# A change to a kernel

A Trainium2 kernel in Tile. Each change is traced through the code before it is run; then its result is given, and at the end why.

## The inputs

From the reference program:

~~~python
D_MODEL = 1024
BATCH = 1
SEQ = 256
DEPTH = 4
DEC_BATCH = 1
DEC_SEQ = 64
PAST_LEN = 256
CHUNK = 64
N_MIXERS = 3
N_RET = (DEPTH + 2) // 3
N_POOL = (DEPTH + 1) // 3
N_ATT = DEPTH // 3
D_FF = 2816
EPS = 1e-6
RET_HEADS = 4
RET_DK = D_MODEL // RET_HEADS
RET_DV = 2 * D_MODEL // RET_HEADS
ROPE_BASE = 10000.0
POOL_WINDOWS = (2, 4, 8, 16)
POOL_GROUPS = 4
POOL_GC = D_MODEL // POOL_GROUPS
POOL_BUF = 15
ATT_HEADS = 16
ATT_HD = D_MODEL // ATT_HEADS
LEFT_CHUNKS = 8
BAND_ROWS = LEFT_CHUNKS * CHUNK
REL_MIN = -(CHUNK - 1)
REL_MAX = 256
REL_SIZE = REL_MAX - REL_MIN + 1
NEG_INF = -1e30
kernel_name = 'hybrid_streaming_encoder_step'
F32 = jnp.float32
_drawn_inputs = setup_inputs
def setup_inputs(seed: int = 0) -> dict:
    key = jax.random.key(seed)
    ks = jax.random.split(key, 26)
    def nrm(k, shape, scale):
        return jax.random.normal(k, shape, F32) * scale
    wc = min(BAND_ROWS, PAST_LEN)
    d = D_MODEL
    return {
        'x_prompt': nrm(ks[0], (BATCH, SEQ, d), 1.0),
        'x_sample': nrm(ks[1], (DEC_BATCH, DEC_SEQ, d), 1.0),
        'c_prompt': nrm(ks[2], (BATCH, d), 1.0),
        'c_sample': nrm(ks[3], (DEC_BATCH, d), 1.0),
        'state_ret': nrm(ks[4], (N_RET, DEC_BATCH, RET_HEADS, RET_DK, RET_DV), 0.5),
        'state_pool': nrm(ks[5], (N_POOL, DEC_BATCH, POOL_BUF, d), 1.0),
        'cache_att_k': nrm(ks[6], (N_ATT, DEC_BATCH, wc, ATT_HEADS, ATT_HD), 1.0),
        'cache_att_v': nrm(ks[7], (N_ATT, DEC_BATCH, wc, ATT_HEADS, ATT_HD), 1.0),
        'norm_g': 1.0 + nrm(ks[8], (DEPTH, 3, d), 0.02),
        'ada_w': nrm(ks[9], (DEPTH, d, 9 * d), 0.5 * d ** -0.5),
        'ada_b': nrm(ks[10], (DEPTH, 9 * d), 0.02),
        'ffn1_w_in': nrm(ks[11], (DEPTH, d, 2 * D_FF), d ** -0.5),
        'ffn1_w_out': nrm(ks[12], (DEPTH, D_FF, d), D_FF ** -0.5),
        'ffn2_w_in': nrm(ks[13], (DEPTH, d, 2 * D_FF), d ** -0.5),
        'ffn2_w_out': nrm(ks[14], (DEPTH, D_FF, d), D_FF ** -0.5),
        'ret_w_in': nrm(ks[15], (N_RET, d, 6 * d), d ** -0.5),
        'ret_w_out': nrm(ks[16], (N_RET, 2 * d, d), (2 * d) ** -0.5),
        'ret_gn_g': 1.0 + nrm(ks[17], (N_RET, RET_HEADS, RET_DV), 0.02),
        'pool_w': nrm(ks[18], (N_POOL, POOL_GROUPS, POOL_GC, POOL_GC), POOL_GC ** -0.5),
        'pool_b': nrm(ks[19], (N_POOL, d), 0.02),
        'pool_scale': 1.0 + nrm(ks[20], (N_POOL, d), 0.02),
        'att_w_qkv': nrm(ks[21], (N_ATT, d, 3 * d), d ** -0.5),
        'att_w_o': nrm(ks[22], (N_ATT, d, d), d ** -0.5),
        'att_q_g': 1.0 + nrm(ks[23], (N_ATT, ATT_HD), 0.02),
        'att_k_g': 1.0 + nrm(ks[24], (N_ATT, ATT_HD), 0.02),
        'att_rel_bias': nrm(ks[25], (N_ATT, ATT_HEADS, REL_SIZE), 0.5),
    }
def setup_inputs(seed=0):
    import zlib
    import numpy as np
    out = dict(_drawn_inputs(seed))
    spreads = {}
    factors = {'cache_att_k': 2.8, 'ret_gn_g': 8.0, 'pool_b': 4.746, 'pool_scale': 8.0, 'att_q_g': 8.0}
    for name, (base, spread) in spreads.items():
        noise = np.random.default_rng([zlib.crc32(name.encode()), seed]).standard_normal(out[name].shape)
        drawn = base * np.exp(spread * noise) if base else spread * noise
        out[name] = __import__('jax').numpy.asarray(drawn.astype(out[name].dtype))
    for name, factor in factors.items():
        out[name] = (out[name] * factor).astype(out[name].dtype)
    return out
~~~

## The kernel

This version passes the check below. Parts that the changes do not touch are left out, as marked.

~~~python
# ... lines 1 to 3 stand in the diff
import concourse.bass as bass
import concourse.tile as tile
from concourse import mybir
from concourse._compat import with_exitstack
F32 = mybir.dt.float32
F32R = mybir.dt.float32r
I32 = mybir.dt.int32
AF = mybir.ActivationFunctionType
ALU = mybir.AluOpType
AX = mybir.AxisListType
PSUM = bass.MemoryType.PSUM
P = 128
D = 1024
KT = D // P
NP_, NS = 256, 64
NT = NP_ + NS
SEQS = ((0, NP_), (NP_, NT))
TOKT = ((0, 128), (128, 256), (256, 320))
NB = NT + 2
NPOOL = NB + 16
DEPTH = 4
# ... lines 25 to 27 left out
RH, RDK, RDV = 4, 256, 512
WINDOWS = (2, 4, 8, 16)
NBUF = 15
NPAIR = 8
HD = 64
REL_MIN, REL_MAX = -63, 256
NEG = -1e30
GAMMA = [1.0 - 2.0 ** (-5.0 - h) for h in range(RH)]
# ... lines 36 to 41 stand in the diff
def sub_tiles(kind, layer):
    j = layer // 3
    out = []
    if kind in ("ffn1", "ffn2"):
        wi, wo = kind + "_w_in", kind + "_w_out"
        for m in range(FT):
            for kt in range(KT):
                out.append((wi, layer, kt, m * P))
                out.append((wi, layer, kt, DFF + m * P))
        for m in range(KT):
            for kt in range(FT):
                out.append((wo, layer, kt, m * P))
    elif kind == "ret":
        for h in range(RH):
            for base, n, w in ((0, 2, RDK), (D, 2, RDK), (2 * D, 4, RDV), (4 * D, 4, RDV)):
                for m in range(n):
                    for kt in range(KT):
                        out.append(("ret_w_in", j, kt, base + h * w + m * P))
        for ms in (range(0, 4), range(4, 8)):
            for kts in (range(0, 12), range(12, 16)):
                for m in ms:
                    for kt in kts:
                        out.append(("ret_w_out", j, kt, m * P))
    elif kind == "pool":
        for g in range(4):
            for m in range(2):
# ... lines 68 to 83 stand in the diff
        starts.append(n)
        n += len(sub_tiles(kind, layer)) // 8
# ... lines 86 to 109 stand in the diff
    def add(self, name, a):
        a = np.asarray(a, np.float32).reshape(P, -1)
        self.at[name] = (self.n, self.n + a.shape[1])
        self.parts.append(a)
        self.n += a.shape[1]
def constants():
    c = Consts()
    c.add("ident", np.eye(P))
    blk = np.zeros((P, 2))
    blk[:64, 0] = 1.0
# ... lines 120 to 125 stand in the diff
    c.add("cos", np.cos(ang.astype(np.float64)))
    c.add("sin", np.sin(ang.astype(np.float64)))
    g = np.array(GAMMA)[None, :, None]
    j = np.arange(P)[:, None, None]
    i = np.arange(256)[None, None, :]
    dec = np.where(i >= j, g ** np.maximum(i - j, 0), 0.0) / 16.0
    c.add("dec", dec)
    kd = np.stack([g[:, :, 0] ** (255 - np.arange(P)[:, None]), g[:, :, 0] ** (127 - np.arange(P)[:, None]),
                   g[:, :, 0] ** np.maximum(63 - np.arange(P)[:, None], 0)], axis=2) / 16.0
    c.add("kdec", kd)
    c.add("qdec", np.broadcast_to(g ** (np.arange(NS) + 1.0)[None, None, :], (P, RH, NS)))
# ... lines 137 to 155 stand in the diff
        self.next_load = 0
        self.split_t = {}
        self.chunk, self.pos = -1, 8
        for _ in range(NRAW):
            self.load()
    def load(self):
        if self.next_load >= len(self.units):
            return
        u = self.units[self.next_load]
        self.next_load += 1
        t = self.k.raw.tile([P, 1024], F32, tag="raw", name="raw")
        src = self.k.wmain[u[1]] if u[0] == "m" else self.k.wada[u[1], u[2]]
        self.nc.sync.dma_start(out=t, in_=src)
        self.loaded.append((u, t))
    def take(self, u):
        got, t = self.loaded.popleft()
        assert got == u, (got, u)
        return t
    def split(self, c):
        if c >= self.total:
            return
        t = self.take(("m", c))
        hi = self.k.split.tile([P, 1024], F32R, tag="hi", name="hi")
        lo = self.k.split.tile([P, 1024], F32R, tag="lo", name="lo")
        self.nc.scalar.activation(out=hi, in_=t, func=AF.Copy)
        self.nc.vector.tensor_tensor(out=lo, in0=t, in1=hi.bitcast(F32), op=ALU.subtract)
        self.load()
        self.split_t[c] = (hi, lo)
    def next_tile(self):
        if self.pos == 8:
# ... lines 186 to 196 stand in the diff
        return hi[:, s], lo[:, s]
class Kernel:
    def __init__(self, ctx, tc, a, subs):
# ... lines 200 to 236 stand in the diff
        self.acc = one.tile([P, 384], F32, tag="acc", name="acc")
        self.cpad = one.tile([P, KT, 32], F32, tag="cpad", name="cpad")
        nc.vector.memset(self.rx, 1.0)
        nc.vector.memset(self.acc, 0.0)
        nc.vector.memset(self.cpad, 0.0)
        self.modv = {}
        self.ada_ps = None
    def mm3(self, out, hi, lo, xh, xl, start, stop):
        t = self.nc.tensor
        t.matmul(out=out, lhsT=hi, rhs=xh, start=start, stop=False)
        t.matmul(out=out, lhsT=hi, rhs=xl, start=False, stop=False)
        t.matmul(out=out, lhsT=lo, rhs=xh, start=False, stop=stop)
    def wide_t(self, name, dt=F32):
        return self.wide.tile([P, NB], dt, tag="w", name=name)
    def parts(self, src):
        hi, lo = self.wide_t("ph", F32R), self.wide_t("pl", F32R)
        self.nc.scalar.activation(out=hi[:, 0:NT], in_=src, func=AF.Copy)
        self.nc.vector.tensor_tensor(out=lo[:, 0:NT], in0=src, in1=hi[:, 0:NT].bitcast(F32), op=ALU.subtract)
        return hi, lo
    def rsqrt(self, m, n):
        v = self.nc.vector
        y = self.small.tile([P, n], F32, tag=f"y{n}", name="y")
        hm = self.small.tile([P, n], F32, tag=f"hm{n}", name="hm")
        t = self.small.tile([P, n], F32, tag=f"nt{n}", name="nt")
        v.tensor_scalar(out=y.bitcast(I32), in0=m.bitcast(I32), scalar1=-0.5, scalar2=1597463007.0,
                        op0=ALU.mult, op1=ALU.add)
        v.tensor_scalar(out=hm, in0=m, scalar1=-0.5, scalar2=None, op0=ALU.mult)
        for _ in range(3):
            v.tensor_tensor(out=t, in0=y, in1=hm, op=ALU.mult)
# ... lines 266 to 313 stand in the diff
            nc.scalar.activation(out=self.xh[:, t, b:e], in_=self.x[:, t, b:e], func=AF.Copy, scale=g[:, t, s:s + 1])
# ... lines 315 to 320 stand in the diff
            sq = self.wide_t("sq")
            nc.scalar.activation(out=sq[:, 0:NT], in_=self.x[:, t, :], func=AF.Square)
            nc.vector.tensor_tensor(out=self.acc[:, 0:NT], in0=self.acc[:, 0:NT], in1=sq[:, 0:NT], op=ALU.add)
    def shift_columns(self, n):
        nc = self.nc
        b = self.modv[3 * n]
        nc.scalar.activation(out=self.xh[:, :, NT:NB], in_=b, func=AF.Copy)
        nc.vector.tensor_tensor(out=self.xl[:, :, NT:NB], in0=b, in1=self.xh[:, :, NT:NB].bitcast(F32), op=ALU.subtract)
    def begin(self):
        nc = self.nc
        st = {}
        def stat():
            ps = self.wk.tile([P, 512], F32, tag="wk", name="stat")
            for k in range(3):
                nc.tensor.matmul(out=ps[:, k:k + 1], lhsT=self.acc[:, P * k:P * k + P], rhs=self.ones,
                                 start=True, stop=True)
            m = self.small.tile([P, 3], F32, tag="m3", name="m3")
            nc.vector.tensor_scalar(out=m, in0=ps[:, 0:3], scalar1=1.0 / D, scalar2=EPS, op0=ALU.mult, op1=ALU.add)
            st["y"] = self.rsqrt(m, 3)
        def spread():
            y = st["y"]
            ps = self.wk.tile([P, 512], F32, tag="wk", name="rps")
            for k, (b, e) in enumerate(TOKT):
# ... lines 344 to 350 stand in the diff
        for s, (b, e) in enumerate(SEQS):
            nc.vector.scalar_tensor_tensor(out=self.x[:, m, b:e], in0=ps[:, b:e], scalar=g[:, m, s:s + 1],
                                           in1=self.x[:, m, b:e], op0=ALU.mult, op1=ALU.add)
        self.after_residual(n, m)
    def after_residual(self, n, m):
        if n + 1 < len(self.subs):
            self.operand(n + 1, m)
        else:
            self.nc.scalar.dma_start(out=self.a["yt"][:, m], in_=self.x[:, m])
    def project(self, ps, ncol=NB):
        for kt in range(KT):
            hi, lo = self.stream.next_tile()
# ... lines 363 to 372 left out
    def ffn(self, n):
        nc = self.nc
        hid = []
        def evac(pg, pu):
            tg = self.normed(pg, "tg")
            self.shifted(tg, AF.Silu)
            tu = self.normed(pu, "tu")
            for s, (b, e) in enumerate(SEQS):
                nc.vector.scalar_tensor_tensor(out=tu[:, b:e], in0=tu[:, b:e], scalar=tu[:, NT + s:NT + s + 1],
                                               in1=tg[:, b:e], op0=ALU.add, op1=ALU.mult)
            hid.append(self.parts(tu[:, 0:NT]))
        self.begin()
        for m in range(FT):
            pg = self.mm.tile([P, 512], F32, tag="mm", name="pg")
            pu = self.mm.tile([P, 512], F32, tag="mm", name="pu")
            for kt in range(KT):
# ... lines 389 to 403 stand in the diff
    def retention(self, n, layer):
        nc, a, j = self.nc, self.a, layer // 3
        with self.tc.tile_pool(name=f"ret{n}", bufs=2) as rp:
            y1 = [None] * (4 * RH)
            self.begin()
            for h in range(RH):
                self.retention_head(rp, j, h, y1)
# ... lines 411 to 422 stand in the diff
            return self.wk.tile([P, 512], F32, tag="wk", name="wk")
        def linear(ps, dst):
            dst.append(self.shifted(self.normed(ps, "lin")))
        def gated(ps):
            g.append(self.shifted(self.normed(ps, "gate"), AF.Silu))
        def rotate(z):
            z0, z1 = (t[:, 0:NT] for t in z)
            r0, r1 = self.wide_t("r0")[:, 0:NT], self.wide_t("r1")[:, 0:NT]
            v_ = nc.vector.tensor_tensor
            v_(out=r0, in0=z0, in1=self.cos, op=ALU.mult)
            v_(out=r1, in0=z1, in1=self.sin, op=ALU.mult)
            v_(out=r0, in0=r0, in1=r1, op=ALU.subtract)
            v_(out=z0, in0=z0, in1=self.sin, op=ALU.mult)
            v_(out=z1, in0=z1, in1=self.cos, op=ALU.mult)
            v_(out=r1, in0=z0, in1=z1, op=ALU.add)
            z[:] = [r0, r1]
        def k_rows(ts):
            ps = wk()
            for i, t in enumerate(ts):
                b, e = TOKT[t]
                for d in range(2):
                    nc.tensor.transpose(out=ps[0:e - b, 256 * i + P * d:256 * i + P * d + P], in_=k[d][:, b:e],
                                        identity=self.ident)
            for i, t in enumerate(ts):
                r = TOKT[t][1] - TOKT[t][0]
                nc.scalar.activation(out=kd[0:r, t, :], in_=ps[0:r, 256 * i:256 * i + 256], func=AF.Copy,
                                     scale=self.kdec[0:r, h, t:t + 1])
        def v_rows(t):
            b, e = TOKT[t]
            ps = wk()
            for i in range(4):
                nc.tensor.transpose(out=ps[0:e - b, P * i:P * i + P], in_=v[i][:, b:e], identity=self.ident)
            nc.scalar.activation(out=vt[0:e - b, t, :], in_=ps[0:e - b, :], func=AF.Copy)
        def scores():
# ... lines 457 to 467 left out
        def attend(t):
# ... lines 469 to 472 left out
            pairs = (((sd[:, 0:128], vt[:, 0]),), ((sd[:, 128:256], vt[:, 0]), (sd[:, 256:384], vt[:, 1])),
# ... lines 474 to 480 left out
        def group_norm():
# ... lines 482 to 492 left out
        def gate(i):
            ps = wk()
            for t, (b, e) in enumerate(TOKT):
                nc.tensor.transpose(out=ps[:, b:e], in_=on[t][0:e - b, P * i:P * i + P],
                                    identity=self.ident[0:e - b, 0:e - b])
            c = 16 * j + 4 * h + i
            y = self.wide_t("y")[:, 0:NT]
            nc.vector.scalar_tensor_tensor(out=y, in0=ps[:, 0:NT], scalar=self.vecs[:, c:c + 1], in1=g[i][:, 0:NT],
                                           op0=ALU.mult, op1=ALU.mult)
            y1[4 * h + i] = self.parts(y)
        def state_prompt(d):
            ps = wk()
            for t in range(2):
                nc.tensor.matmul(out=ps, lhsT=kd[:, t, P * d:P * d + P], rhs=vt[:, t], start=t == 0, stop=t == 1)
            st = rp.tile([P, RDV], F32, tag="st", name="st")
            nc.scalar.activation(out=st, in_=ps, func=AF.Copy)
            nc.gpsimd.dma_start(out=a["ret_p"][j, h, d], in_=st)
        def state_sample(d):
            ps = wk()
            nc.tensor.matmul(out=ps, lhsT=kd[0:NS, 2, P * d:P * d + P], rhs=vt[0:NS, 2], start=True, stop=True)
            st = rp.tile([P, RDV], F32, tag="st", name="st")
            nc.vector.scalar_tensor_tensor(out=st, in0=s0[:, d], scalar=float(GAMMA[h] ** 64), in1=ps,
                                           op0=ALU.mult, op1=ALU.add)
            nc.gpsimd.dma_start(out=a["ret_s"][j, h, d], in_=st)
# ... lines 517 to 538 stand in the diff
            ps = {}
            for kts in (range(0, early), range(early, nk)):
                for m in ms:
                    if kts.start == 0:
                        ps[m] = self.mm.tile([P, 512], F32, tag="mm", name="po")
                    for kt in kts:
                        hi, lo = self.stream.next_tile()
                        if not started:
                            started = True
                            if n + 1 < len(self.subs):
# ... lines 549 to 555 left out
    def pooling(self, n, layer):
        nc, a = self.nc, self.a
        nc_ = nc.vector
        with self.tc.tile_pool(name=f"pool{n}", bufs=3) as pp:
# ... lines 560 to 567 left out
            add = pp.tile([P, KT, 2], F32, tag="add", name="add", bufs=1)
# ... lines 569 to 573 left out
            for m in range(KT):
                ps.append(self.mm.tile([P, 512], F32, tag="mm", name="pm"))
                for kt in range(2):
                    hi, lo = self.stream.next_tile()
# ... lines 578 to 594 left out
    def pool_tile(self, pp, n, m, ps, gain, add):
        nc = self.nc
        tt = nc.vector.tensor_tensor
# ... lines 598 to 600 left out
        tt(out=t, in0=ps[m][:, 0:NPOOL], in1=self.rx, op=ALU.mult)
# ... lines 602 to 607 left out
        cur, done = ext, 0
        for i in range(g + 1):
            w = pp.tile([P, width], F32, tag=f"win{i % 2}", name="win")
            lo, sh = done + (1 << i), 1 << i
            tt(out=w[:, lo:], in0=cur[:, lo:], in1=cur[:, lo - sh:width - sh], op=ALU.add)
            cur, done = w, lo
        tt(out=cur[:, NBUF:NBUF + 16], in0=cur[:, NBUF:NBUF + 16], in1=self.cnt[:, g, :], op=ALU.mult)
        for s, (eb, ee, b, e) in enumerate(ends):
            nc.vector.scalar_tensor_tensor(out=t[:, b:e], in0=cur[:, eb:ee], scalar=1.0 / WINDOWS[g], in1=ext[:, eb:ee],
                                           op0=ALU.mult, op1=ALU.subtract)
        for s, (b, e) in enumerate(SEQS):
            nc.scalar.activation(out=t[:, b:e], in_=t[:, b:e], func=AF.Identity, scale=gain[:, m, s:s + 1],
                                 bias=add[:, m, s:s + 1])
        tt(out=self.x[:, m, :], in0=self.x[:, m, :], in1=t[:, 0:NT], op=ALU.add)
        self.after_residual(n, m)
    def attention(self, n, layer):
        nc, a = self.nc, self.a
# ... lines 625 to 649 stand in the diff
            t = self.shifted(self.normed(ps, name))
            z[name] = t[:, 0:NT]
            if name == "v":
                nc.gpsimd.dma_start(out=a["v_o"][hp], in_=t[:, 0:NT])
            else:
                sq = self.wide_t("sq")
                nc.scalar.activation(out=sq[:, 0:NT], in_=t[:, 0:NT], func=AF.Square)
                z[name + "2"] = sq
        def stats():
# ... lines 659 to 670 left out
        def v_rows():
            ps = wk()
            for t, (b, e) in enumerate(TOKT):
                nc.tensor.transpose(out=ps[0:e - b, P * t:P * t + P], in_=z["v"][:, b:e], identity=self.ident)
            nc.scalar.activation(out=vt[:, 0:2].rearrange("p a b -> p (a b)"), in_=ps[:, 0:256], func=AF.Copy)
            nc.scalar.activation(out=vt[0:NS, 2], in_=ps[0:NS, 256:384], func=AF.Copy)
        def keys():
# ... lines 678 to 703 left out
        def prompt_scores():
            q, k = z["q"], z["kq"]
            parts = []
# ... lines 707 to 716 left out
        def sample_scores():
# ... lines 718 to 728 left out
        def turn(e):
            ps = wk()
            src = [pr[:, c:min(c + P, 1088)] for c in range(384 * e, min(384 * e + 384, 1088), P)]
            for i, p in enumerate(src):
                r = p.shape[1]
                nc.tensor.transpose(out=ps[0:r, P * i:P * i + P], in_=p, identity=self.ident)
            if e < 2:
                nc.scalar.activation(out=pt[e], in_=ps[:, 0:384], func=AF.Copy)
            else:
                nc.scalar.activation(out=pt[e][:, 0:256], in_=ps[:, 0:256], func=AF.Copy)
                nc.scalar.activation(out=pt[e][0:NS, 256:384], in_=ps[0:NS, 256:384], func=AF.Copy)
        def values():
            ps = wk()
            for e in range(2):
                r = slice(64 * e, 64 * e + 64)
                s = pt[2].rearrange("p (t x) -> p t x", t=3)[:, :, 64 * e:64 * e + 64]
                for out, pairs in ((ps[r, 0:128], ((vt[:, 0, r], pt[e][:, 0:128]),)),
                                   (ps[r, 128:256], ((vt[:, 0, r], pt[e][:, 128:256]), (vt[:, 1, r], pt[e][:, 256:384]))),
                                   (ps[r, 256:320], ((cv[:, 0, r], s[:, 0]), (cv[:, 1, r], s[:, 1]),
                                                     (vt[0:NS, 2, r], s[0:NS, 2])))):
# ... lines 749 to 774 stand in the diff
        elif kind == "ret":
            k.retention(n, layer)
        elif kind == "pool":
            k.pooling(n, layer)
        else:
            k.attention(n, layer)
@with_exitstack
def kernel_body(ctx, tc, a, subs=SUBS):
    with tc.manual_schedule():
        build(ctx, tc, a, subs)
def feature_major(v, n):
    return np.ascontiguousarray(np.asarray(v).reshape(n, KT, P).transpose(2, 0, 1))
def lay_out(inputs, subs=SUBS):
    i = {k: np.asarray(v) for k, v in inputs.items()}
    f = np.float32
    tiles = [t for kind, layer in subs for t in sub_tiles(kind, layer)]
    wmain = np.empty((len(tiles) // 8, P, 8, P), f)
    for n, (w, j, kt, col) in enumerate(tiles):
# ... lines 793 to 806 stand in the diff
    fs = fb[0:NS, :, 0:NT].reshape(NS, NPAIR, 2, NT)
    qg, kg = i["att_q_g"][0], i["att_k_g"][0]
    vecs = np.concatenate([
        feature_major(i["ret_gn_g"].reshape(4, D), 4).reshape(P, 32),
        feature_major(i["pool_b"], 1).reshape(P, KT),
        feature_major(i["pool_scale"], 1).reshape(P, KT),
        np.tile(qg, 2)[:, None], np.tile(kg, 2)[:, None], np.tile(qg, 2)[:, None], np.tile(kg, 2)[:, None],
    ], axis=1)
    return {
# ... lines 816 to 824 stand in the diff
        "ckt": i["cache_att_k"][0, 0].reshape(NP_, NPAIR, P).transpose(2, 1, 0),
        "cv": i["cache_att_v"][0, 0].reshape(2, P, D).transpose(1, 0, 2),
        "fb": fb.reshape(P, NPAIR, 2, 384),
        "fs": fs.transpose(2, 0, 1, 3).reshape(P, NPAIR, NT),
    }
OUTS = {
    "yt": (P, KT, NT),
    "ret_p": (2, RH, 2, P, RDV),
    "ret_s": (2, RH, 2, P, RDV),
    "pool_o": (P, KT, 2, NBUF),
# ... lines 835 to 837 left out
def kernel(**inputs):
# ... lines 839 to 846 left out
    for name, shape in OUTS.items():
# ... lines 848 to 851 left out
    got = {name: np.asarray(r[f"out_{name}"]) for name in OUTS}
# ... lines 853 to 861 left out
~~~

## The check

Each version is built for the chip and then run in the instruction-level simulator with its race detector on. The run must end, and the outputs must be finite and agree with the reference within bounds. A version can fail by a data race, a semaphore race, a deadlock, NaN or inf, wrong values, a read of memory that it has not written, or a refusal by the build. The simulator fills memory that was never written with NaN and refuses most reads of bytes that still belong to an earlier tile. Tile gives a tile its slot at its first write; tiles of one tag take their slots in the order in which the code first writes them, while other ready work may be reordered; a deadlock over slots is found when the kernel is built. The race detector takes semaphore waits and drains, with what follows from them, as order. Queue order serves between TensorE's matmuls and transposes, except in the row-tile case below; on another engine it does not order a compute instruction's write after an earlier compute instruction's read, whatever the distance. It also counts as data races, when nothing orders them, two engines on one PSUM bank and 32-partition quadrant, reads included; two matmuls from different row tiles of one tiling mode into one bank and quadrant; and two Pool instructions in which different Q7 cores both read or both write the same 16 partitions, the cores being counted from each operand's start partition. A wait on an engine's compute instruction covers its earlier compute instructions. Most reads of SBUF or PSUM bytes last written under another tensor's name are refused, padding included.

## Change 1, to the kernel above

~~~diff
--- before.py
+++ after.py
@@ -1,3 +1,4 @@
+import heapq
 from collections import deque
 from contextlib import ExitStack
 import numpy as np
@@ -36,6 +37,8 @@
 SUBS = []
 for _i in range(DEPTH):
     SUBS += [("ffn1", _i), (("ret", "pool", "att")[_i % 3], _i), ("ffn2", _i)]
+ROOM_IN = {"ffn": 0.17, "ret": 0.1, "poo": 0.0, "att": 0.0}
+ROOM_OUT = {"ffn": 0.45, "ret": 0.45, "poo": 0.0, "att": 0.3}
 AHEAD = 3
 NRAW = 6
 NSPLIT = AHEAD + 1
@@ -68,16 +71,22 @@
                 for kt in range(2):
                     out.append(("pool_w", (j, g), kt, m * P))
     else:
-        for hp in range(NPAIR):
-            for base in (0, D, 2 * D):
+        for hp, part in att_columns():
+            for base in ((0, D), (2 * D,))[part]:
                 for kt in range(KT):
                     out.append(("att_w_qkv", j, kt, base + hp * P))
         for ms in (range(0, 4), range(4, 8)):
-            for kts in (range(0, 7), range(7, 8)):
+            for kts in (range(0, 6), range(6, 8)):
                 for m in ms:
                     for kt in kts:
                         out.append(("att_w_o", j, kt, m * P))
     return out
+def att_columns():
+    late = (NPAIR - 3, NPAIR - 2, NPAIR - 1)
+    out = []
+    for hp in range(NPAIR):
+        out += [(hp, 0)] if hp in late else [(hp, 0), (hp, 1)]
+    return out + [(hp, 1) for hp in late]
 def chunk_starts(subs):
     starts, n = [], 0
     for kind, layer in subs:
@@ -86,24 +95,37 @@
     return starts, n
 def ada_plan(subs):
     starts, total = chunk_starts(subs)
-    due = {}
-    for n in range(len(subs)):
-        kind = subs[n][0]
+    due, room = {}, [0.0] * total
+    for n, (kind, layer) in enumerate(subs):
         w_in = {"ffn1": 44, "ffn2": 44, "ret": 48, "att": 24, "pool": 0}[kind]
         due[3 * n + 2] = starts[n] + w_in
         if n + 1 < len(subs):
             due[3 * n + 3] = starts[n] + w_in
             due[3 * n + 4] = starts[n] + w_in
-    order = [v for v in sorted(due)]
+        size = len(sub_tiles(kind, layer)) // 8
+        for c in range(size):
+            room[starts[n] + c] = (ROOM_IN if c < w_in else ROOM_OUT)[kind[:3]]
+    order = sorted(due)
+    got = np.concatenate([[0.0], np.cumsum(room)])
     plan = {}
+    on_pe, done = [], 0
+    for v in order:
+        if got[due[v] - 2] >= done + KT:
+            for t in range(KT):
+                done += 1
+                c = max(1, int(np.searchsorted(got, done - 1e-6)) - 1)
+                plan.setdefault(c, []).append(("d", v, t))
+        else:
+            on_pe.append(v)
     at = 2.0
-    for i, v in enumerate(order):
-        rest = min((due[u] - 2 - at) / (2.0 * (k + 1)) for k, u in enumerate(order[i:]))
-        step = max(0.0, min(rest, 9.0))
+    for i, v in enumerate(on_pe):
+        rest = min((due[u] - 2 - at) / (2.0 * (k + 1)) for k, u in enumerate(on_pe[i:]))
         for half in range(2):
-            plan.setdefault(int(at), []).append((v, half))
-            at += step
+            plan.setdefault(int(at), []).append(("a", v, half))
+            at += max(0.0, rest)
     return plan
+def ada_layout(subs):
+    return {v: what for todo in ada_plan(subs).values() for what, v, _ in todo} | {0: "a", 1: "a"}
 class Consts:
     def __init__(self):
         self.at, self.parts, self.n = {}, [], 0
@@ -120,6 +142,9 @@
     blk[64:, 1] = 1.0
     c.add("blk", blk)
     c.add("ones", np.ones((P, 1)))
+    return c
+def tables():
+    c = Consts()
     half = RDK // 2
     inv = np.float32(10000.0) ** (-np.arange(half, dtype=np.float32) / np.float32(half))
     ang = np.arange(NT, dtype=np.float32)[None, :] * inv.astype(np.float32)[:, None]
@@ -137,19 +162,18 @@
     cnt = np.stack([w / np.minimum(np.arange(16) + 1.0, w) for w in WINDOWS])
     c.add("cnt", np.broadcast_to(cnt[None], (P, 4, 16)))
     return c
-CONSTS = constants()
+CONSTS, TABLES = constants(), tables()
 class Stream:
     def __init__(self, k, subs):
         self.k, self.nc = k, k.nc
         self.plan = ada_plan(subs)
         _, self.total = chunk_starts(subs)
-        self.units = []
-        for v in (1, 0):
-            self.units += [("a", v, kt) for kt in range(KT)]
-        self.units += [("m", c) for c in range(min(AHEAD, self.total))]
+        self.units = [("a", 1, kt) for kt in range(KT)]
+        self.units += [("a", 0, kt) for kt in range(6)] + [("m", 0)] + [("a", 0, kt) for kt in range(6, 8)]
+        self.units += [("m", c) for c in range(1, min(AHEAD, self.total))]
         for n in range(self.total):
-            for v, half in self.plan.get(n, []):
-                self.units += [("a", v, 4 * half + i) for i in range(4)]
+            for what, v, i in self.plan.get(n, []):
+                self.units += [("a", v, 4 * i + kt) for kt in range(4)] if what == "a" else [("d", v, i)]
             if n + AHEAD < self.total:
                 self.units.append(("m", n + AHEAD))
         self.loaded = deque()
@@ -186,11 +210,15 @@
             self.split_t.pop(self.chunk, None)
             self.chunk += 1
             self.pos = 0
-            if self.chunk:
-                self.k.tick()
-            for v, half in self.plan.get(self.chunk, []):
-                self.k.ada_half(v, half)
+            self.k.tick()
+            for what, v, i in self.plan.get(self.chunk, []):
+                if what == "a":
+                    self.k.ada_pe(v, range(4 * i, 4 * i + 4))
+                else:
+                    self.k.ada_dve(v, i)
             self.split(self.chunk + AHEAD)
+        elif self.pos == 4:
+            self.k.tick()
         hi, lo = self.split_t[self.chunk]
         s = slice(self.pos * P, (self.pos + 1) * P)
         self.pos += 1
@@ -200,37 +228,41 @@
         self.tc, self.nc, self.a = tc, tc.nc, a
         self.subs = subs
         self.wmain, self.wada = a["wmain"], a["wada"]
-        self.todo, self.bg = deque(), deque()
+        self.now, self.queued, self.queue = 0, 0, []
+        self.rx_at = 0
         one = self.one = ctx.enter_context(tc.tile_pool(name="one", bufs=1))
         self.raw = ctx.enter_context(tc.tile_pool(name="raw", bufs=NRAW))
         self.split = ctx.enter_context(tc.tile_pool(name="split", bufs=NSPLIT))
-        self.mod = ctx.enter_context(tc.tile_pool(name="mod", bufs=3))
+        self.mod = ctx.enter_context(tc.tile_pool(name="mod", bufs=4))
         self.small = ctx.enter_context(tc.tile_pool(name="small", bufs=2))
-        self.wide = ctx.enter_context(tc.tile_pool(name="wide", bufs=54))
+        self.wide = ctx.enter_context(tc.tile_pool(name="wide", bufs=50))
         self.mm = ctx.enter_context(tc.tile_pool(name="mm", bufs=4, space=PSUM))
         self.wk = ctx.enter_context(tc.tile_pool(name="wk", bufs=3, space=PSUM))
         self.adap = ctx.enter_context(tc.tile_pool(name="adap", bufs=1, space=PSUM))
         def load(name, shape):
             t = one.tile(shape, F32, tag=name, name=name)
-            self.nc.gpsimd.dma_start(out=t, in_=a[name])
+            self.nc.sync.dma_start(out=t, in_=a[name])
             return t
         nc = self.nc
         self.ct = load("ct", [P, KT, 2])
         self.x = load("xt", [P, KT, NT])
-        self.norm_g = load("norm_g2", [P, 3 * DEPTH, KT, 2])
-        self.ada_b = load("ada_b2", [P, 9 * DEPTH, KT, 2])
+        self.norm_g = load("norm_gt", [P, 3 * DEPTH, KT, 1])
+        self.ada_b = load("ada_bt", [P, 9 * DEPTH, KT, 1])
         cst = load("cst", [P, CONSTS.n])
-        self.vecs = load("vecs", [P, 52])
-        def const(name, *dims):
-            lo, hi = CONSTS.at[name]
-            ap = cst[:, lo:hi]
-            if len(dims) == 2:
-                ap = ap.rearrange("p (a b) -> p a b", b=dims[1])
-            return ap
-        self.ident, self.blk, self.ones = const("ident"), const("blk"), const("ones")
-        self.cos, self.sin = const("cos"), const("sin")
-        self.dec, self.kdec = const("dec", RH, 256), const("kdec", RH, 3)
-        self.qdec, self.cnt = const("qdec", RH, NS), const("cnt", 4, 16)
+        self.ident, self.blk, self.ones = cst[:, 0:P], cst[:, P:P + 2], cst[:, P + 2:P + 3]
+        def load_late():
+            tab = load("tab", [P, TABLES.n])
+            self.vecs = load("vecs", [P, 52])
+            def const(name, *dims):
+                lo, hi = TABLES.at[name]
+                ap = tab[:, lo:hi]
+                return ap.rearrange("p (a b) -> p a b", b=dims[1]) if dims else ap
+            self.cos, self.sin = const("cos"), const("sin")
+            self.dec, self.kdec = const("dec", RH, 256), const("kdec", RH, 3)
+            self.qdec, self.cnt = const("qdec", RH, NS), const("cnt", 4, 16)
+        self.load_late = load_late
+        self.cb = one.tile([P, 2, D], F32, tag="cb", name="cb")
+        self.junk = one.tile([P, D], F32, tag="junk", name="junk")
         self.xh = one.tile([P, KT, NPOOL], F32R, tag="xh", name="xh")
         self.xl = one.tile([P, KT, NPOOL], F32R, tag="xl", name="xl")
         self.rx = one.tile([P, NPOOL], F32, tag="rx", name="rx")
@@ -266,48 +298,57 @@
             v.tensor_tensor(out=t, in0=t, in1=y, op=ALU.mult)
             v.scalar_tensor_tensor(out=y, in0=t, scalar=1.5, in1=y, op0=ALU.add, op1=ALU.mult)
         return y
-    def tick(self, n=3):
-        while n and self.todo:
-            f = self.todo.popleft()
-            if f is None:
-                break
-            f()
-            n -= 1
-        for _ in range(2 if len(self.bg) > 4 else 1):
-            if self.bg:
-                self.bg.popleft()()
+    def at(self, delay, f):
+        self.queued += 1
+        heapq.heappush(self.queue, (self.now + delay, self.queued, f))
+    def after_norm(self, delay, f):
+        self.at(max(delay, self.rx_at - self.now), f)
+    def tick(self):
+        self.now += 1
+        while self.queue and self.queue[0][0] <= self.now:
+            heapq.heappop(self.queue)[2]()
     def flush(self):
-        while self.todo:
-            f = self.todo.popleft()
-            if f is not None:
-                f()
-        while self.bg:
-            self.bg.popleft()()
-    def ada_half(self, v, half):
+        while self.queue:
+            heapq.heappop(self.queue)[2]()
+    def ada_pe(self, v, kts):
         nc = self.nc
-        if half == 0:
-            self.ada_ps = self.adap.tile([P, 256], F32, tag="ada", name="ada")
-        for i in range(4):
-            kt = 4 * half + i
+        for kt in kts:
+            if kt == 0:
+                self.ada_ps = self.adap.tile([P, 256], F32, tag="ada", name="ada")
             t = self.stream.take(("a", v, kt))
             for j in range(4):
                 nc.tensor.matmul(out=self.ada_ps[32 * j:32 * j + 32, :], lhsT=self.cpad[:, kt, :],
                                  rhs=t[:, 256 * j:256 * j + 256], start=kt == 0, stop=kt == KT - 1)
             self.stream.load()
-        if half == 0:
-            return
+        if kts[-1] == KT - 1:
+            tr = self.small.tile([P, KT, 32], F32, tag="adat", name="adat")
+            nc.vector.transpose(out=tr.rearrange("p t s -> p (t s)"), in_=self.ada_ps)
+            o = self.mod.tile([P, KT, 2], F32, tag=f"mod{v % 3}", name="mod")
+            self.ada_end(v, o, tr[:, :, 0:2])
+    def ada_dve(self, v, i):
+        nc = self.nc
+        if i == 0:
+            self.modv[v] = self.mod.tile([P, KT, 2], F32, tag=f"mod{v % 3}", name="mod")
+        t = self.stream.take(("d", v, i))
+        for s in range(2):
+            nc.vector.scalar_tensor_tensor(out=self.junk, in0=t, scalar=1.0, in1=self.cb[:, s], op0=ALU.mult,
+                                           op1=ALU.mult, accum_out=self.modv[v][:, i, s:s + 1])
+        self.stream.load()
+        if i == KT - 1:
+            self.ada_end(v, self.modv[v], self.modv[v])
+    def ada_end(self, v, o, src):
+        tt = self.nc.vector
         n, what = divmod(v, 3)
-        tr = self.small.tile([P, KT, 32], F32, tag="adat", name="adat")
-        nc.vector.transpose(out=tr.rearrange("p t s -> p (t s)"), in_=self.ada_ps)
-        o = self.mod.tile([P, KT, 2], F32, tag=f"mod{what}", name="mod")
-        nc.vector.tensor_tensor(out=o, in0=tr[:, :, 0:2], in1=self.ada_b[:, v], op=ALU.add)
+        dims = [P, KT, 2]
+        tt.tensor_tensor(out=o, in0=src, in1=self.ada_b[:, v].to_broadcast(dims), op=ALU.add)
         kind = self.subs[n][0]
         if what == 1:
-            nc.vector.scalar_tensor_tensor(out=o, in0=o, scalar=1.0, in1=self.norm_g[:, n], op0=ALU.add, op1=ALU.mult)
+            tt.scalar_tensor_tensor(out=o, in0=o, scalar=1.0, in1=self.norm_g[:, n].to_broadcast(dims),
+                                    op0=ALU.add, op1=ALU.mult)
         elif what == 2 and kind in ("ffn1", "ffn2"):
-            nc.vector.tensor_scalar(out=o, in0=o, scalar1=0.5, scalar2=None, op0=ALU.mult)
+            tt.tensor_scalar(out=o, in0=o, scalar1=0.5, scalar2=None, op0=ALU.mult)
         self.modv[v] = o
-    def operand(self, n, t):
+    def operand(self, n, t, squares=True):
         nc = self.nc
         g = self.modv[3 * n + 1]
         for s, (b, e) in enumerate(SEQS):
@@ -315,6 +356,10 @@
         for s, (b, e) in enumerate(SEQS):
             nc.vector.scalar_tensor_tensor(out=self.xl[:, t, b:e], in0=self.x[:, t, b:e], scalar=g[:, t, s:s + 1],
                                            in1=self.xh[:, t, b:e].bitcast(F32), op0=ALU.mult, op1=ALU.subtract)
+        if squares:
+            self.squares(t)
+    def squares(self, t):
+        nc = self.nc
         if t == 0:
             nc.scalar.activation(out=self.acc[:, 0:NT], in_=self.x[:, t, :], func=AF.Square)
         else:
@@ -344,7 +389,9 @@
                 nc.tensor.matmul(out=ps[:, b:e], lhsT=y[:, k:k + 1].to_broadcast([P, P]), rhs=self.ident[:, 0:e - b],
                                  start=True, stop=True)
             nc.vector.tensor_copy(out=self.rx[:, 0:NT], in_=ps[:, 0:NT])
-        self.todo.extend([stat, None, spread, None])
+        self.at(3, stat)
+        self.at(6, spread)
+        self.rx_at = self.now + 6
     def residual(self, n, m, ps):
         nc = self.nc
         g = self.modv[3 * n + 2]
@@ -389,15 +436,16 @@
                 for ps in (pg, pu):
                     hi, lo = self.stream.next_tile()
                     self.mm3(ps[:, 0:NB], hi, lo, self.xh[:, kt, 0:NB], self.xl[:, kt, 0:NB], kt == 0, kt == KT - 1)
-            self.todo.append(lambda pg=pg, pu=pu: evac(pg, pu))
+            self.after_norm(1, lambda pg=pg, pu=pu: evac(pg, pu))
         for m in range(KT):
             po = self.mm.tile([P, 512], F32, tag="mm", name="po")
             for kt in range(FT):
                 hi, lo = self.stream.next_tile()
                 if m == 0 and kt == 0:
-                    self.flush()
                     if n + 1 < len(self.subs):
                         self.shift_columns(n + 1)
+                if kt >= len(hid):
+                    self.flush()
                 h, l = hid[kt]
                 self.mm3(po[:, 0:NT], hi, lo, h[:, 0:NT], l[:, 0:NT], kt == 0, kt == FT - 1)
             self.residual(n, m, po)
@@ -411,12 +459,12 @@
             self.out_projection(n, 4 * RH, 12, y1)
     def retention_head(self, rp, j, h, y1):
         nc, a = self.nc, self.a
-        s0 = rp.tile([P, 2, RDV], F32, tag="s0", name="s0")
+        s0 = rp.tile([P, 2, RDV], F32, tag="s0", name="s0", bufs=1)
         nc.gpsimd.dma_start(out=s0, in_=a["s0"][j, h])
         q, k, v, g, o, on = [], [], [], [], [], []
         vt = rp.tile([P, 3, RDV], F32, tag="vt", name="vt", bufs=1)
         kd = rp.tile([P, 3, RDK], F32, tag="kd", name="kd", bufs=1)
-        sd = rp.tile([P, 448], F32, tag="sd", name="sd")
+        sd = rp.tile([P, 448], F32, tag="sd", name="sd", bufs=1)
         qd = rp.tile([P, 2, NS], F32, tag="qd", name="qd")
         mv = self.small.tile([P, 3, 2], F32, tag="mv", name="mv")
         def wk():
@@ -517,22 +565,27 @@
         def column(f):
             ps = self.mm.tile([P, 512], F32, tag="mm", name="pr")
             self.project(ps)
-            self.todo.append(lambda: f(ps))
-        def later(*fs):
-            self.todo.append(lambda: self.bg.extend(fs))
+            self.after_norm(1, lambda: f(ps))
         for z in (q, k):
             for _ in range(2):
                 column(lambda ps, z=z: linear(ps, z))
-            self.todo.append(lambda z=z: rotate(z))
-        later(lambda: k_rows((0, 1)), scores, lambda: k_rows((2,)))
+            self.after_norm(1, lambda z=z: rotate(z))
+        self.at(4, lambda: k_rows((0, 1)))
+        self.at(5, scores)
+        self.at(6, lambda: k_rows((2,)))
         for _ in range(4):
             column(lambda ps: linear(ps, v))
-        later(lambda: v_rows(0), lambda: v_rows(1), lambda: v_rows(2), lambda: attend(0), lambda: attend(1),
-              lambda: attend(2), group_norm)
+        for t in range(3):
+            self.at(3 + t, lambda t=t: v_rows(t))
+            self.at(6 + t, lambda t=t: attend(t))
+        self.at(8, group_norm)
+        for i in range(4):
+            self.at(12 + i, lambda i=i: gate(i))
+        for d in range(2):
+            self.at(16 + d, lambda d=d: state_prompt(d))
+            self.at(18 + d, lambda d=d: state_sample(d))
         for _ in range(4):
             column(gated)
-        later(lambda: gate(0), lambda: gate(1), lambda: gate(2), lambda: gate(3), lambda: state_prompt(0),
-              lambda: state_prompt(1), lambda: state_sample(0), lambda: state_sample(1))
     def out_projection(self, n, nk, early, operands):
         started = False
         for ms in (range(0, 4), range(4, 8)):
@@ -625,25 +678,29 @@
         with self.tc.tile_pool(name=f"att{n}", bufs=2) as ap:
             o1 = [None] * NPAIR
             self.begin()
-            for hp in range(NPAIR):
-                self.attention_pair(ap, hp, o1)
-            self.out_projection(n, NPAIR, 7, o1)
+            pairs = [self.attention_pair(ap, hp, o1) for hp in range(NPAIR)]
+            for hp, part in att_columns():
+                pairs[hp][part]()
+            self.out_projection(n, NPAIR, 6, o1)
     def attention_pair(self, ap, hp, o1):
         nc, a = self.nc, self.a
         ts = nc.vector.tensor_scalar
-        fb = ap.tile([P, 2, 384], F32, tag="fb", name="fb")
-        nc.gpsimd.dma_start(out=fb, in_=a["fb"][:, hp])
-        nc.gpsimd.memset(fb[0:64, :, 320:384], NEG)
-        fs = ap.tile([P, NT], F32, tag="fs", name="fs")
-        nc.gpsimd.dma_start(out=fs, in_=a["fs"][:, hp])
-        ck = ap.tile([P, NP_], F32, tag="ck", name="ck")
-        nc.gpsimd.dma_start(out=ck, in_=a["ckt"][:, hp])
-        cv = ap.tile([P, 2, P], F32, tag="cv", name="cv")
-        nc.gpsimd.dma_start(out=cv, in_=a["cv"][:, :, P * hp:P * hp + P])
-        vt = ap.tile([P, 3, P], F32, tag="vt", name="vt")
-        pr = ap.tile([P, 1088], F32, tag="pr", name="pr")
-        pt = [ap.tile([P, 384], F32, tag=f"pt{e}", name="pt", bufs=1) for e in range(3)]
+        fb, fs, ck, cv, vt, pr, pt = (None,) * 7
         z = {}
+        def start():
+            nonlocal fb, fs, ck, cv, vt, pr, pt
+            fb = ap.tile([P, 2, 384], F32, tag="fb", name="fb")
+            nc.gpsimd.dma_start(out=fb, in_=a["fb"][:, hp])
+            nc.gpsimd.memset(fb[0:64, :, 320:384], NEG)
+            fs = ap.tile([P, NT], F32, tag="fs", name="fs")
+            nc.gpsimd.dma_start(out=fs, in_=a["fs"][:, hp])
+            ck = ap.tile([P, NP_], F32, tag="ck", name="ck")
+            nc.gpsimd.dma_start(out=ck, in_=a["ckt"][:, hp])
+            cv = ap.tile([P, 2, P], F32, tag="cv", name="cv", bufs=3)
+            nc.gpsimd.dma_start(out=cv, in_=a["cv"][:, :, P * hp:P * hp + P])
+            vt = ap.tile([P, 3, P], F32, tag="vt", name="vt")
+            pr = ap.tile([P, 1088], F32, tag="pr", name="pr")
+            pt = [ap.tile([P, 384], F32, tag=f"pt{e}", name="pt", bufs=1) for e in range(3)]
         def wk():
             return self.wk.tile([P, 512], F32, tag="wk", name="wk")
         def linear(ps, name):
@@ -749,26 +806,40 @@
                     for i, (w, x) in enumerate(pairs):
                         nc.tensor.matmul(out=out, lhsT=w, rhs=x, start=i == 0, stop=i == len(pairs) - 1)
             o1[hp] = self.parts(ps[:, 0:NT])
-        for name in ("q", "k", "v"):
+        def column(name):
             ps = self.mm.tile([P, 512], F32, tag="mm", name="pr")
             self.project(ps)
-            self.todo.append(lambda ps=ps, name=name: linear(ps, name))
-        self.todo.append(lambda: self.bg.extend([
-            stats, v_rows, keys, prompt_scores, sample_scores, lambda: turn(0), lambda: turn(1), lambda: turn(2),
-            values]))
+            self.after_norm(1, lambda: linear(ps, name))
+        def first():
+            start()
+            column("q")
+            column("k")
+            for delay, f in ((3, stats), (6, keys), (8, prompt_scores), (9, sample_scores), (12, lambda: turn(0)),
+                             (13, lambda: turn(1)), (14, lambda: turn(2)), (16, values)):
+                self.at(delay, f)
+        def second():
+            column("v")
+            self.at(3, v_rows)
+        return first, second
 def build(ctx, tc, a, subs=SUBS):
     k = Kernel(ctx, tc, a, subs)
     nc = k.nc
     k.stream = Stream(k, subs)
     nc.scalar.activation(out=k.cpad[:, :, 0:2], in_=k.ct, func=AF.Silu)
-    for v in (1, 0):
-        for half in range(2):
-            k.ada_half(v, half)
-    for c in range(AHEAD):
+    for t in range(KT):
+        k.squares(t)
+    k.ada_pe(1, range(KT))
+    for t in range(KT):
+        k.operand(0, t, squares=False)
+    k.ada_pe(0, range(0, 6))
+    k.stream.split(0)
+    k.ada_pe(0, range(6, 8))
+    k.shift_columns(0)
+    for c in range(1, AHEAD):
         k.stream.split(c)
-    for t in range(KT):
-        k.operand(0, t)
-    k.shift_columns(0)
+    k.load_late()
+    nc.gpsimd.dma_start(out=k.cb, in_=a["cb"])
+    nc.scalar.activation(out=k.cb, in_=k.cb, func=AF.Silu)
     for n, (kind, layer) in enumerate(subs):
         if kind in ("ffn1", "ffn2"):
             k.ffn(n)
@@ -793,14 +864,16 @@
         wmain[n // 8, :, n % 8] = i[w][j][kt * P:(kt + 1) * P, col:col + P]
     wmain = wmain.reshape(-1, P, 1024)
     nv = 3 * len(subs)
-    wada = np.empty((nv, KT, P, 4, KT, 32), f)
+    wada = np.empty((nv, KT, P, 1024), f)
+    layout = ada_layout(subs)
     for v in range(nv):
         w = i["ada_w"][v // 9][:, (v % 9) * D:(v % 9 + 1) * D]
-        wada[v] = w.reshape(KT, P, KT, 4, 32).transpose(0, 1, 3, 2, 4)
-    wada = wada.reshape(nv, KT, P, 1024)
+        if layout[v] == "a":
+            wada[v] = w.reshape(KT, P, KT, 4, 32).transpose(0, 1, 3, 2, 4).reshape(KT, P, 1024)
+        else:
+            wada[v] = w.reshape(D, KT, P).transpose(1, 2, 0)
     x = np.concatenate([i["x_prompt"][0], i["x_sample"][0]], axis=0)
     c = np.stack([i["c_prompt"][0], i["c_sample"][0]])
-    two = lambda z: np.ascontiguousarray(np.broadcast_to(z[..., None], z.shape + (2,)))
     rb = i["att_rel_bias"][0]
     rbx = np.concatenate([np.repeat(rb[:, :1], 64, axis=1), rb, np.repeat(rb[:, -1:], 128, axis=1)], axis=1)
     fb = np.stack([rbx[:, p:p + 384][:, ::-1] for p in range(P)], axis=0)
@@ -816,9 +889,11 @@
         "wmain": wmain, "wada": wada,
         "xt": x.reshape(NT, KT, P).transpose(2, 1, 0),
         "ct": c.reshape(2, KT, P).transpose(2, 1, 0),
-        "norm_g2": two(feature_major(i["norm_g"].reshape(3 * DEPTH, D), 3 * DEPTH)),
-        "ada_b2": two(feature_major(i["ada_b"].reshape(9 * DEPTH, D), 9 * DEPTH)),
+        "cb": np.broadcast_to(c[None], (P, 2, D)),
+        "norm_gt": feature_major(i["norm_g"].reshape(3 * DEPTH, D), 3 * DEPTH)[..., None],
+        "ada_bt": feature_major(i["ada_b"].reshape(9 * DEPTH, D), 9 * DEPTH)[..., None],
         "cst": np.concatenate(CONSTS.parts, axis=1),
+        "tab": np.concatenate(TABLES.parts, axis=1),
         "vecs": vecs,
         "s0": i["state_ret"][:, 0].reshape(2, RH, 2, P, RDV).transpose(0, 1, 3, 2, 4),
         "buf": np.concatenate([i["state_pool"][0, 0], np.zeros((1, D), f)]).reshape(16, KT, P).transpose(2, 1, 0),
~~~

### Trace

1. Hunks in order.
 - heapq import; ROOM tables.
 - `att_columns` reorders weights; the output projection is split at 6.
 - `ada_plan` yields "a" items (TensorE) and "d" items (VectorE).
 - constants are split into `cst` and `tab`.
 - `Stream.units` and `next_tile` change; ticks come twice a chunk.
 - Pools: mod 4, wide 50; new `cb`, `junk`; bias and gain stored once.
 - A heap replaces `todo`/`bg`; `ada_pe`, `ada_dve`, `ada_end`, `squares`.
 - ffn, retention and attention use delays; `s0` and `sd` get bufs=1, `cv` bufs=3.
 - `build` and `lay_out` follow.

2. Does load order equal take order? Units: a1 kt 0–7, a0 kt 0–5, m0, a0 kt 6–7, m1, m2. `build` runs `ada_pe(1, range(KT))`, `ada_pe(0, range(0, 6))`, `split(0)`, `ada_pe(0, range(6, 8))`, then splits 1 and 2. These match. Later, both sides walk `plan[n]` and then chunk n+3. Every take is followed by a load, so raw's six slots turn over in order.

3. Which vectors go to VectorE? An ffn has 44+22 chunks and room 7.48+9.9; a retention has 48+16 and room 12.
 - v=2, 3, 4: due 44, `got[42]` = 7.14, below 8, so TensorE at chunks 2, 8, 15, 22, 28, 35.
 - v=5: due 114, `got[112]` = 21.98, so "d" at chunks 5 to 45. v=6 needs 16: "d", ending near 62. v=7 needs 24: TensorE.
 - Middle: v=12 is "d" from about 183 to 203, while v=15 is on TensorE near 155 and 174.
 - Last: v=35 is "d", since `got[666]` is about 155 against 144.
 Each "d" ends before its due chunk. TensorE vectors are sequential, so the one `ada` bank never holds open groups of two vectors.

4. Can tag mod0 run short? v=15 takes its slot before v=12. Around chunk 183 the tag holds 15, 12 and perhaps 9, whose reader ran at 174. Four slots hold them. mod1 is all TensorE here and holds about two or three. In mod2, v=8 starts near 65 while v=5 still serves the retention to 130: two or three slots. No shortage.

5. Is the VectorE product right? The "d" layout is `w.reshape(D, KT, P).transpose(1, 2, 0)`: tile i, partition p holds all 1024 inputs of output 128i+p. `cb[:, s]` is the activated row s on every partition. The accumulator receives the sum of products; eight i by two s fill all 16 columns of `modv[v]` before `ada_end` reads them in place. The Trainium skill's page on VectorE counts the accumulator output as a separate read instruction; Tile tracks `junk` and the accumulator column as operands. `cb` is loaded, then activated in place, before the first "d" at chunk 5. All operands are SBUF fp32 from partition 0. The exact accumulate operation of this form is not in the printed code; addition is the working reading.

6. Are moved constants present? `cst` is 128+2+1 columns, matching the three slices. `tab` and `vecs` are written in `load_late` before the first sub-layer; the earlier code uses only `x`, `ct`, `norm_g` and `ada_b`. `[P, KT, 1]` broadcast to `[P, KT, 2]` matches the host arrays.

7. ffn timing. Let begin be tick T. Stat is at T+3, spread at T+6, `rx_at` = T+6. Column pair m=0 takes ticks T+1..T+4, and its evac runs at T+6 after spread (earlier serial). m=1 runs to T+8. m=2's first matmul follows tick T+9, so its two `mm` slots have had their reader issued. The last pair's evac comes with the first tick of the output part, and `if kt >= len(hid): self.flush()` covers any lag. `hid` needs 44 wide slots plus about two: below 50.

8. Retention timing, head from tick 0. k ends at 8: k_rows 12, scores 13, k_rows 14. v ends at 16: v_rows 19–21, attend 22–24, group_norm 24. Gates 28–31, state_prompt 32–33, state_sample 34–35. The next head's `kd` is first written at 36, after 35; `vt` at 43; `sd` at 37. These single slots turn over in written order.

9. `s0` with bufs=1: head 1's load is written at tick 24, but head 0 reads its `s0` at 34 and 35. Could that block? The load must await `state_sample`. That needs an `st` slot (two exist), freed by the `ret_p` DMA, also on the Pool queue and written later. If Pool's queue were fixed strictly as written this would be a cycle. Ready work may be reordered past an instruction that lacks its slot, and the `ret_p` DMA is ready once its `st` is filled. So the cycle closes only if `manual_schedule` forbids that; its meaning is not printed. This stays the main risk.

10. Attention. A first part takes 4 ticks, a second 2. Late parts: pairs 5, 6, 7 end first at 34, 38, 42; seconds end at 44, 46, 48; v_rows 47, 49, 51; values 50, 54, 58. Each v_rows precedes its values. `cv` of pair 7, written at 38, awaits pair 4's values at 44, which need nothing later on Pool. `vt` of pair 2 at 21 follows pair 0's values at 20. `pt` of pair 1 at 22 follows 20 likewise. `o1[7]` arrives at 58, while the split-at-6 projection reaches it near 55; whether a flush stands there is in lines left out.

11. Space in attention, bytes per partition, unrounded. one: 58,388; raw 24,576; split 32,768; mod 768; small, as printed, 2,192; wide 50×1,288 = 64,400; sum 183,092. Attention: fb 6,144, fs 2,560, ck 2,048, cv 1,536, vt 3,072, pr 8,704, pt 4,608 = 28,672. Total 211,764, against about 212,992 (208 KiB, by the Trainium skill's page on SBUF). It fits by 1,228, too little for a 51st wide tile. Rounding every tile to 32 bytes gives about 213,216, 224 over. The limit itself is given as approximate, so this is open, not a certain refusal. Retention changes by about −96 and fits as before.

12. Races. New VectorE and ScalarE work has Tile-made waits. `ada_pe` keeps the four 32-column tiles in separate quadrants; the transpose reads after the last matmul. No added instruction gives Pool a new pair on shared partitions.

13. Weighing: no certain fault is found. The two live risks are the single `s0` slot ahead of the `ret_p` DMA (a deadlock) and the narrow attention space (a refusal). The riskiest new access is the accumulation into `self.modv[v][:, i, s:s + 1]`, closed by `if i == KT - 1` before `ada_end`. The forecast is a pass, with moderate confidence.

Verdict before the run: it passes the check (chance of passing: 62 in 100).

### Result

The version was refused by the build.

~~~text
ValueError: Not enough space for pool "att7" with 29.5 kb per partition, max_allocated=0 in MemoryType.SB. There was 26.625 kb per partition left
  Pool allocated at kernel.py:678
  line 925, in kernel: kernel_body(tc, a)
~~~

## Trying a fix

The message refuses pool "att7": it asks for 29.5 kb per partition and 26.625 kb is left. Per partition, fb takes 6,144 bytes, fs 2,560, ck 2,048, vt 3,072, pr 8,704 and pt 4,608. With `bufs=3`, cv takes 3 x 1,024 = 3,072, where step 11 counts 1,536. The sum is 30,208 bytes, exactly 29.5 kb, and 2,944 bytes are missing. The third cv slot accounts for only 1,024 of them; the added `cb` (8,192) and `junk` (4,096) in pool `one` outweigh the savings elsewhere. A repair must free 2,944 bytes. One of the six raw slots holds 4,096. Every take is followed by a load, so five slots turn over in the same order, while cv, pr and wide keep the slots that the delays rely on.

~~~diff
--- before.py
+++ after.py
@@ -41,5 +41,5 @@
 ROOM_OUT = {"ffn": 0.45, "ret": 0.45, "poo": 0.0, "att": 0.3}
 AHEAD = 3
-NRAW = 6
+NRAW = 5
 NSPLIT = AHEAD + 1
 def sub_tiles(kind, layer):
~~~

Space left at "att7" becomes 27,264 + 4,096 = 31,360 bytes against 30,208, with 1,152 spare. The first five loads are issued in `Stream`, and each later one follows the readers of the oldest tile, so no wait on a raw slot closes a cycle. The refusal may have hidden a deadlock: `s0` has one slot, and its load for the next head is written on Pool's queue before the `ret_p` stores. That is the main remaining risk. Chance of passing: 66 in 100.

The patched version deadlocked.

~~~text
DeadlockException: Deadlock detected!
Tile s0_3538 (needed by I-3539, InstDMACopy from kernel.py::463) is waiting for a slot of tag 's0' (without tag= or offset=, a tile's tag is its name) of pool 'ret1' (bufs=1); all of that tag's slots are held by s0_2986.
Tile wk_3870 (needed by I-3871, InstMatmult from kernel.py::509) is waiting for a slot of tag 'wk' (without tag= or offset=, a tile's tag is its name) of pool 'wk' (bufs=3); all of that tag's slots are held by wk_3805, wk_3823, wk_3850.
Tile st_3807 (needed by I-3808, InstTensorScalarPtr from kernel.py::562) is waiting for a slot of tag 'st' (without tag= or offset=, a tile's tag is its name) of pool 'ret1' (bufs=2); all of that tag's slots are held by st_3749, st_3768.
[cut]
~~~

### A second try, on top of the first

The run shows that the space refusal is gone and that a deadlock it hid now shows. The message, cut at its end, names three waits; step 9 left this cycle open. Head 1's `s0` load is written on Pool's queue at tick 24. With `bufs=1` it waits for `state_sample` of head 0, at ticks 34 and 35. That step needs an `st` slot; both are held until the `ret_p` stores, which stand behind the load on the same queue. The `wk` wait follows, since the blocked evacuation keeps its bank. The added `bufs=1` on `s0` set it off. The load must have a slot without those stores: two slots give it one, and head 2's load at tick 48 comes after head 0's last reads.

~~~diff
--- before.py
+++ after.py
@@ -460,5 +460,5 @@
     def retention_head(self, rp, j, h, y1):
         nc, a = self.nc, self.a
-        s0 = rp.tile([P, 2, RDV], F32, tag="s0", name="s0", bufs=1)
+        s0 = rp.tile([P, 2, RDV], F32, tag="s0", name="s0")
         nc.gpsimd.dma_start(out=s0, in_=a["s0"][j, h])
         q, k, v, g, o, on = [], [], [], [], [], []
~~~

Head 1's load takes the free slot, so the `ret_p` stores behind it can run and free `st`. The second slot costs 4,096 bytes in the retention pools, which the first try's raw slot already gave back; by step 11's count they stay about 96 bytes under the original. The cut part of the message may hold another wait. Attention also puts loads on Pool's queue ahead of later stores, but there only a few wide slots are held by them. Chance of passing: 77 in 100.

The patched version passed the check.

The check passed, so the second `s0` slot breaks the deadlock; the patched version was not run on a chip. The patch cures both faults for the check. It gives up one raw slot, so one load fewer can be in flight, and the change's single `s0` slot. The raw hunk alone removed the space refusal; the `s0` hunk was not run without it. That attention's Pool stores hold only a few wide slots rests partly on left-out lines.

## Why change 1 failed

The first rule is the message's: a pool must fit in what the open pools leave. Before the change there was no `cb` or `junk`, and `cv` had two slots. Unrounded, the net growth while attention is open is 6,816 bytes: 12,288 for the two new tiles, 192 for `mod` and 1,024 for `cv`, less 1,536 for the gains and biases and 5,152 for four wide tiles.

The second rule shows in the deadlock report and the pass after it. A first write that lacks a slot holds up later work on its queue here, so its slot must not depend on work written behind it on that queue. Two `s0` slots protected the next head's load before the change, because one of them was already free.

On a chip. The build refuses this version, so no program exists and nothing reaches a chip.

The trace in hindsight. Step 11 went wrong on one term, the bytes of `cv`: its 1,536 is half of the 3 x 1,024 that the tile takes with `bufs=3`. With its own 183,092 for the other pools, the corrected sum is 213,300, which is 308 over 212,992 before any rounding, not 1,228 under. Its padded total becomes 214,752, 1,760 over. The build counts still more: 27,264 left implies 185,728 used if the limit is 208 KiB. The printed code therefore pointed to a refusal, and the padded overrun was waved away as "open".

Step 9 traced the right cycle and left it open in the hope that the `ret_p` store would be reordered past the blocked load. The first message reports space alone; the first try's run shows that the deadlock is real, and the pass of the patched version shows that a second `s0` slot ends it. Step 13 named both risks and still forecast a pass.

To carry over. When a change adds resident tiles or raises `bufs`, recompute each tile as shape times dtype times slots, padding included, for the sub-layer whose pool is open. A margin of about 1 KiB calls for recounting every term before it is called a fit. When a change lowers `bufs` or moves a slot's last readers later, look at each load that is written before those readers, and ask whether they need, directly or through another wait, anything written later on the load's own queue.
